# A change to a kernel

A Trainium2 kernel in Tile. Each change is traced through the code before it is run; then its result is given, and at the end why.

## The inputs

From the reference program:

~~~python
D_MODEL = 1024
BATCH = 1
SEQ = 4096
DEPTH = 1
CHUNK = 64
Q_BLOCK = 128
FOX_HEADS = 8
FOX_HEAD_DIM = 64
FOX_WIDTH = FOX_HEADS * FOX_HEAD_DIM
RET_HEADS = 4
RET_HEAD_DIM = 128
RET_WIDTH = RET_HEADS * RET_HEAD_DIM
D_MIX = FOX_WIDTH + RET_WIDTH
SPLIT_SIZES = [FOX_WIDTH, FOX_WIDTH, FOX_WIDTH, FOX_WIDTH, FOX_HEADS, RET_WIDTH, RET_WIDTH, RET_WIDTH, RET_WIDTH]
D_IN = sum(SPLIT_SIZES)
ROPE_BASE = 10000.0
NORM_EPS = 1e-6
GN_EPS = 1e-5
kernel_name = "hybrid_fox_retention_block"
_drawn_inputs = setup_inputs
def setup_inputs(seed: int = 0) -> dict:
    key = jax.random.key(seed)
    kx, kg1, kin, kfb, kout, kg2 = jax.random.split(key, 6)
    x = jax.random.normal(kx, (BATCH, SEQ, D_MODEL), jnp.float32)
    pre_norm_gain = 1.0 + 0.02 * jax.random.normal(kg1, (DEPTH, D_MODEL), jnp.float32)
    w_in = jax.random.normal(kin, (DEPTH, D_MODEL, D_IN), jnp.float32) * (D_MODEL ** -0.5)
    fox_forget_bias = jnp.linspace(1.0, 6.0, FOX_HEADS, dtype=jnp.float32)[None, :] + 0.01 * jax.random.normal(kfb, (DEPTH, FOX_HEADS), jnp.float32)
    w_out = jax.random.normal(kout, (DEPTH, D_MIX, D_MODEL), jnp.float32) * (D_MIX ** -0.5)
    post_norm_gain = 1.0 + 0.02 * jax.random.normal(kg2, (DEPTH, D_MODEL), jnp.float32)
    return {"x": x, "pre_norm_gain": pre_norm_gain, "w_in": w_in, "fox_forget_bias": fox_forget_bias, "w_out": w_out, "post_norm_gain": post_norm_gain}
def setup_inputs(seed=0):
    import zlib
    import numpy as np
    out = dict(_drawn_inputs(seed))
    spreads = {}
    factors = {}
    for name, (base, spread) in spreads.items():
        noise = np.random.default_rng([zlib.crc32(name.encode()), seed]).standard_normal(out[name].shape)
        drawn = base * np.exp(spread * noise) if base else spread * noise
        out[name] = __import__('jax').numpy.asarray(drawn.astype(out[name].dtype))
    for name, factor in factors.items():
        out[name] = (out[name] * factor).astype(out[name].dtype)
    return out
~~~

## The kernel

This version passes the check below.

~~~python
import math
from contextlib import ExitStack
import concourse.bass as bass
import concourse.tile as tile
from concourse import mybir
from concourse._compat import with_exitstack
F32 = mybir.dt.float32
F32R = mybir.dt.float32r
F16 = mybir.dt.float16
BF16 = mybir.dt.bfloat16
AF = mybir.ActivationFunctionType
ALU = mybir.AluOpType
AX = mybir.AxisListType
D = 1024
KT = 8
FH = 8
RH = 4
NEG = -1.0e30
NORM_EPS = 1e-6
GN_EPS = 1e-5
PSHIFT = 24.0
PASSES = ((0, 0), (0, 1), (1, 0))
COST_MM = 216.0
PLO_POOL = (1,)
@with_exitstack
def kernel_body(
    ctx: ExitStack,
    tc: tile.TileContext,
    x: bass.AP,
    pre_gain: bass.AP,
    w_in: bass.AP,
    fbias: bass.AP,
    w_out: bass.AP,
    post_gain: bass.AP,
    rope: bass.AP,
    cst: bass.AP,
    chunk_decay,
    out: bass.AP,
):
    nc = tc.nc
    S = x.shape[1]
    NT = S // 128
    NB = S // 512
    x2 = x[0]
    w2 = w_in[0]
    wo2 = w_out[0]
    out2 = out[0]
    KC = max(8, NB + 1)
    BUFS = dict(w=8, xt=8, kc=KC, vt=KC, s4=5, xq=4, lq=2, s2=9, z1=5, pf=2, ph=5, pl=5, sm=13, cc=2, st=2, mx=2, pv=2, gen=2)
    sbp = ctx.enter_context(tc.tile_pool(name="sbp", bufs=1))
    psp = ctx.enter_context(tc.tile_pool(name="psp", bufs=1, space=bass.MemoryType.PSUM))
    drp = ctx.enter_context(tc.tile_pool(name="drp", bufs=1, space=bass.MemoryType.DRAM))
    cnt = [0]
    def SB(tag, shape, dt=F32):
        cnt[0] += 1
        return sbp.tile(shape, dt, tag=tag, name=f"{tag}_{cnt[0]}", bufs=BUFS.get(tag, 1))
    def PS(tag):
        cnt[0] += 1
        return psp.tile([128, 512], F32, tag=tag, name=f"{tag}_{cnt[0]}", bufs=BUFS[tag])
    def DR(name, shape, dt=F32):
        return drp.tile(shape, dt, tag=name, name=name)
    def f32(ap):
        return ap.bitcast(F32)
    def mm(o, lhsT, rhs, start, stop):
        nc.tensor.matmul(out=o, lhsT=lhsT, rhs=rhs, start=start, stop=stop, skip_group_check=True)
    def dma(o, i):
        nc.sync.dma_start(out=o, in_=i)
    chains = []
    def spawn(gen):
        if next(gen, None) is not None:
            chains.append(gen)
    def tick():
        for c in list(chains):
            if next(c, None) is None:
                chains.remove(c)
    def flush():
        while chains:
            tick()
    def tt(o, a, b, op):
        nc.vector.tensor_tensor(out=o, in0=a, in1=b, op=op)
    def ts(o, a, s1, s2, op0, op1):
        nc.vector.tensor_scalar(out=o, in0=a, scalar1=s1, scalar2=s2, op0=op0, op1=op1)
    def stt(o, a, s, b, op0, op1):
        nc.vector.scalar_tensor_tensor(out=o, in0=a, scalar=s, in1=b, op0=op0, op1=op1)
    XT = DR("XT", [NB, KT, 128, 2, 512])
    QL = [DR(f"QL{h}", [2, 64, S]) for h in range(FH)]
    KL = [DR(f"KL{h}", [2, 64, S]) for h in range(FH)]
    CK = DR("CK", [3, FH, S])
    ZO = DR("ZO", [3, 512])
    VD = [DR(f"VD{g}", [4, 128, NT, 129], F16) for g in range(2)]
    ZD = [DR(f"ZD{g}", [4, 128, NT, 64]) for g in range(2)]
    MX = [DR(f"MX{b}", [KT, 128, 4, 128]) for b in range(NB)]
    NC1 = 256 + RH * 128 + 2 * RH
    csb = SB("csb", [128, NC1])
    tri = csb[:, 0:128]
    idf = csb[:, 128:256]
    dpt = csb[:, 256 : 256 + RH * 128].rearrange("p (h i) -> p h i", h=RH)
    kdec = csb[:, 256 + RH * 128 : 256 + RH * 128 + RH]
    epsp = csb[:, 256 + RH * 128 + RH : NC1]
    idb = SB("idb", [128, 128], BF16)
    maskT = SB("maskT", [128, 128], BF16)
    maskM = SB("maskM", [128, 128], BF16)
    gain = SB("gain", [128, KT])
    fbb = SB("fbb", [128, FH])
    wff = SB("wff", [128, KT, FH])
    nhalf = SB("nhalf", [128, 4])
    onesr = SB("onesr", [1, 128])
    vsc = [SB(f"vsc{g}", [128, 2]) for g in range(2)]
    state = [SB(f"state{h}", [128, 5, 128]) for h in range(2)]
    def setup():
        dma(gain, pre_gain[0].rearrange("(k p) -> p k", p=128))
        dma(csb, cst[:, 0:NC1])
    def setup2():
        dma(wff, w2[:, 2048 : 2048 + FH].rearrange("(k p) e -> p k e", p=128))
        dma(fbb, fbias[0:1, :].to_broadcast([128, FH]))
        nc.vector.memset(nhalf, -0.5)
        nc.vector.memset(onesr, 1.0)
        mk = SB("s2", [128, 2, 128])
        dma(mk, cst[:, NC1 : NC1 + 256].rearrange("p (a i) -> p a i", a=2))
        zo = SB("s2", [3, 512])
        nc.vector.memset(zo, 1.0)
        nc.vector.memset(zo[0:1], 0.0)
        dma(ZO, zo)
        on = SB("s2", [FH, 512])
        nc.vector.memset(on, 1.0)
        for b in range(NB):
            dma(CK[0, :, b * 512 : (b + 1) * 512], on)
        nc.vector.tensor_copy(out=idb, in_=idf)
        nc.vector.tensor_copy(out=maskT, in_=mk[:, 0, :])
        nc.vector.tensor_copy(out=maskM, in_=mk[:, 1, :])
    def w_raw(g, k):
        raw = SB("s4" if g else "kc", [128, 4, 256])
        if g < 4:
            base = 0 if g < 2 else 2048 + FH
            src = w2[k * 128 : (k + 1) * 128, base : base + 2048].rearrange("p (s c) -> p s c", s=4)
            dma(raw, src[:, :, (g % 2) * 256 : (g % 2) * 256 + 256])
        else:
            dma(raw, wo2[k * 128 : (k + 1) * 128, :].rearrange("p (s c) -> p s c", s=4))
        return raw
    def w_split(g, k, raw):
        wt = SB("w", [128, 2, 1024 + FH], F32R)
        r = raw.rearrange("p s c -> p (s c)")
        if g == 4:
            nc.scalar.copy(out=wt[:, 0, 0:1024], in_=r)
            tt(wt[:, 1, 0:1024], r, f32(wt[:, 0, 0:1024]), ALU.subtract)
            return wt
        if g == 0:
            parts = [(r[:, 0:768], 0, 768), (wff[:, k, :], 768, 776), (r[:, 768:1024], 776, 1032)]
        else:
            parts = [(r, 0, 1024)]
        gk = gain[:, k : k + 1]
        for src, a, b in parts:
            nc.scalar.activation(out=wt[:, 0, a:b], in_=src, func=AF.Copy, scale=gk)
            stt(wt[:, 1, a:b], src, gk, f32(wt[:, 0, a:b]), ALU.mult, ALU.subtract)
        return wt
    def v_scale(g, W):
        mk = SB("sm", [128, KT])
        for k in range(KT):
            nc.vector.tensor_reduce(out=mk[:, k : k + 1], in_=f32(W[k][:, 0, 512:768]), axis=AX.X, op=ALU.max, apply_absolute_value=True)
        m1 = SB("sm", [128, 1])
        nc.vector.tensor_reduce(out=m1, in_=mk, axis=AX.X, op=ALU.max)
        p = PS("gen")
        nc.tensor.transpose(p[0:1, 0:128], m1, idf)
        m2 = SB("sm", [1, 1])
        nc.vector.tensor_reduce(out=m2, in_=p[0:1, 0:128], axis=AX.X, op=ALU.max)
        ts(m2, m2, 1e-30, 1.0 / 32.0, ALU.max, ALU.mult)
        p2 = PS("gen")
        mm(p2[:, 0:1], onesr, m2, True, True)
        nc.vector.tensor_copy(out=vsc[g][:, 1:2], in_=p2[:, 0:1])
        nc.vector.reciprocal(out=vsc[g][:, 0:1], in_=vsc[g][:, 1:2])
        ts(vsc[g][:, 0:1], vsc[g][:, 0:1], 0.5, None, ALU.mult, ALU.bypass)
    def a_load(b, i):
        xs = []
        for t in (2 * i, 2 * i + 1):
            xt_ = SB("s4", [128, D])
            dma(xt_, x2[b * 512 + t * 128 : b * 512 + (t + 1) * 128, :])
            xs.append(xt_)
        return xs
    def ptt(o, a, b, op):
        nc.gpsimd.tensor_tensor(out=o, in0=a, in1=b, op=op)
    def rstd_of(ss, n, scale, eps):
        v, r, a = (SB("sm", [128, 4])[:, 0:n] for _ in range(3))
        nc.gpsimd.tensor_scalar(out=v, in0=ss[:, 0:n], scalar1=scale, scalar2=eps, op0=ALU.mult, op1=ALU.add)
        ptt(r, v, nhalf[:, 0:n], ALU.pow)
        ptt(a, r, r, ALU.mult)
        ptt(a, a, v, ALU.mult)
        nc.gpsimd.tensor_scalar(out=a, in0=a, scalar1=-0.5, scalar2=1.5, op0=ALU.mult, op1=ALU.add)
        ptt(r, r, a, ALU.mult)
        return r
    def a_norm(xs):
        ss = SB("sm", [128, 4])
        for t in range(2):
            junk = SB("s2", [128, D], BF16)
            nc.scalar.activation(out=junk, in_=xs[t], func=AF.Square, accum_out=ss[:, t : t + 1])
            yield 1
        r = rstd_of(ss, 2, 1.0 / D, NORM_EPS)
        yield 1
        yield 1
        for t in range(2):
            ts(xs[t], xs[t], r[:, t : t + 1], None, ALU.mult, ALU.bypass)
            yield 1
    def split_bank(p, o):
        nc.scalar.copy(out=o[:, 0, :], in_=p)
        tt(o[:, 1, :], p, f32(o[:, 0, :]), ALU.subtract)
    def a_k(b, xs, i, k, X):
        if i == 0:
            X.append(SB("xt" if b % 2 == 0 else "kc", [128, 2, 512], F32R))
        o = X[k]
        p = PS("gen")
        for t in range(2):
            nc.tensor.transpose(p[:, t * 128 : (t + 1) * 128], xs[t][:, k * 128 : (k + 1) * 128], idf)
        sl = slice(i * 256, i * 256 + 256)
        nc.scalar.copy(out=o[:, 0, sl], in_=p[:, 0:256])
        yield 1
        tt(o[:, 1, sl], p[:, 0:256], f32(o[:, 0, sl]), ALU.subtract)
        if i == 1:
            for _ in range(3):
                yield 1
            dma(XT[b, k], f32(o))
    def xt_load(b, k):
        o = SB("xt", [128, 2, 512], F32R)
        dma(f32(o), XT[b, k])
        return o
    def unit(outs, lhs, rhss):
        for k in range(KT):
            for i, (pw, px) in enumerate(PASSES):
                for o, r in zip(outs, rhss):
                    mm(o, lhs(k, pw, px), r(k, pw, px), k == 0 and i == 0, k == KT - 1 and i == 2)
            yield k
    def unit_T(W, X, col, p):
        return unit([p], lambda k, pw, px: W[k][:, pw, col : col + 128], [lambda k, pw, px: X[k][:, px, :]])
    def unit_N(W, X, t, cols, ps):
        return unit(
            ps,
            lambda k, pw, px: X[k][:, px, t * 128 : (t + 1) * 128],
            [lambda k, pw, px, c=c: W[k][:, pw, c[0] : c[1]] for c in cols],
        )
    def evac_qk(p, g, b, j):
        ih = 1 if j < 2 else 0
        if g == 0:
            hi, lo = SB("xq", [128, 512], F32R), SB("lq", [128, 512], F32R)
        else:
            st = SB("s4", [128, 2, 512], F32R)
            hi, lo = st[:, ih, :], st[:, 1 - ih, :]
        nc.scalar.copy(out=hi, in_=p)
        yield 1
        tt(lo, p, f32(hi), ALU.subtract)
        for _ in range(3):
            yield 1
        dst = QL if j < 2 else KL
        sl = slice(b * 512, (b + 1) * 512)
        for a in range(2):
            h = 4 * g + 2 * (j % 2) + a
            ps = slice(a * 64, (a + 1) * 64)
            if g == 0:
                dma(dst[h][ih, :, sl], f32(hi[ps]))
                dma(dst[h][1 - ih, :, sl], f32(lo[ps]))
            else:
                dma(dst[h][:, :, sl].rearrange("w p t -> p w t"), f32(st[ps]))
    def fox_stage():
        vst = SB("s4", [128, 4, 4, 129], F16)
        nc.gpsimd.memset(vst[:, :, :, 64:65], 1.0)
        return vst, [None]
    def evac_vz(pv_, pz, g, b, t, vst, zst, pf_=None, ff=None):
        if t % 2 == 0:
            zst[0] = SB("s2", [128, 4, 2, 64])
        zs = zst[0]
        f = vsc[g][:, 0:1]
        pvh = pv_.rearrange("p (h d) -> p h d", h=4)
        nc.scalar.activation(out=vst[:, :, t, 0:64], in_=pvh, func=AF.Copy, scale=f)
        th = SB("z1", [128, 256])
        nc.scalar.activation(out=th, in_=pz, func=AF.Tanh, scale=0.5)
        if pf_ is not None:
            tt(ff[:, t, :], pf_, fbb, ALU.add)
        yield 1
        stt(vst[:, :, t, 65:129], pvh, f, vst[:, :, t, 0:64], ALU.mult, ALU.subtract)
        stt(zs[:, :, t % 2, :], th.rearrange("p (h d) -> p h d", h=4), 1.0, pz.rearrange("p (h d) -> p h d", h=4), ALU.add, ALU.mult)
        for _ in range(3):
            yield 1
        if t % 2:
            dma(ZD[g][:, :, 4 * b + t - 1 : 4 * b + t + 1, :].rearrange("h p t d -> p h (t d)"), zs.rearrange("p h t d -> p h (t d)"))
        if t == 3:
            dma(VD[g][:, :, 4 * b : 4 * b + 4, :].rearrange("h p t d -> p h (t d)"), vst.rearrange("p h t d -> p h (t d)"))
    def forget_block(b, ff):
        n = 4 * FH
        f = ff.rearrange("p t h -> p (t h)")
        a = SB("sm", [128, n])
        e = SB("sm", [128, n])
        y = SB("sm", [128, n])
        q = SB("sm", [128, n])
        y2 = SB("sm", [128, n])
        yield 1
        yield 1
        stt(a, f, -1.0, f, ALU.mult, ALU.min)
        yield 1
        nc.scalar.activation(out=e, in_=a, func=AF.Exp)
        yield 1
        ts(y, e, 2.0, None, ALU.add, ALU.bypass)
        yield 1
        nc.vector.reciprocal(out=y, in_=y)
        yield 1
        tt(y, y, e, ALU.mult)
        yield 1
        tt(y2, y, y, ALU.mult)
        yield 1
        ts(q, y2, 1.0 / 17.0, None, ALU.mult, ALU.bypass)
        for c in (15.0, 13.0, 11.0, 9.0, 7.0, 5.0, 3.0):
            yield 1
            stt(q, q, 1.0 / c, y2, ALU.add, ALU.mult)
        yield 1
        stt(q, q, 1.0, y, ALU.add, ALU.mult)
        ts(a, f, 0.0, None, ALU.min, ALU.bypass)
        yield 1
        lf = SB("sm", [128, 4, FH])
        stt(lf.rearrange("p t h -> p (t h)"), q, -2.0, a, ALU.mult, ALU.add)
        yield 1
        yield 1
        p = PS("gen")
        for t in range(4):
            mm(p[0:FH, t * 128 : (t + 1) * 128], lf[:, t, :], tri, t == 0, t == 3)
        yield 1
        c = SB("s2", [FH, 512])
        carry = carries[-1]
        for t in range(4):
            sl = slice(t * 128, (t + 1) * 128)
            if t == 0 and carry is None:
                nc.vector.tensor_copy(out=c[:, sl], in_=p[0:FH, sl])
            else:
                prev = carry[:, 511:512] if t == 0 else c[:, t * 128 - 1 : t * 128]
                ts(c[:, sl], p[0:FH, sl], prev, None, ALU.add, ALU.bypass)
            yield 1
        carries.append(c)
        hi, lo = SB("xq", [FH, 512], F32R), SB("lq", [FH, 512], F32R)
        nc.scalar.activation(out=hi, in_=c, func=AF.Copy, scale=-8.0)
        yield 1
        stt(lo, c, -8.0, f32(hi), ALU.mult, ALU.subtract)
        for _ in range(3):
            yield 1
        dma(CK[1, :, b * 512 : (b + 1) * 512], f32(hi))
        dma(CK[2, :, b * 512 : (b + 1) * 512], f32(lo))
    carries = [None]
    def phase_f0():
        setup()
        xa = a_load(0, 0)
        raws = [w_raw(0, 0)]
        xb = a_load(0, 1)
        raws.append(w_raw(0, 1))
        setup2()
        spawn(a_norm(xa))
        flush()
        W = []
        X = []
        for k in range(KT):
            W.append(w_split(0, k, raws[k]))
            if k + 2 < KT:
                raws.append(w_raw(0, k + 2))
            spawn(a_k(0, xa, 0, k, X))
            tick()
        spawn(a_norm(xb))
        flush()
        for k in range(KT):
            spawn(a_k(0, xb, 1, k, X))
            tick()
        v_scale(0, W)
        for b in range(NB):
            more = b + 1 < NB
            nX = []
            todo = []
            if more:
                xa = a_load(b + 1, 0)
                xb = a_load(b + 1, 1)
                todo = [(xa, 0, k) for k in range(KT)] + [(xb, 1, k) for k in range(KT)]
            ff = SB("sm", [128, 4, FH])
            ticks = [0]
            def f0_tick(last_k=None):
                ticks[0] += 1
                n = ticks[0]
                tick()
                if more:
                    if n == 9:
                        spawn(a_norm(xa))
                    if n == 18:
                        spawn(a_norm(xb))
                    if n >= 28 and n % 2 == 0 and todo:
                        xs, i, k = todo.pop(0)
                        spawn(a_k(b + 1, xs, i, k, nX))
            for j in range(4):
                p = PS("st")
                for k in unit_T(W, X, j * 128, p):
                    f0_tick()
                spawn(evac_qk(p, 0, b, j))
            vst, zst = fox_stage()
            for t in range(4):
                pa = PS("mx")
                pb = PS("pv")
                last = not more and t == 3
                for k in unit_N(W, X, t, ((512, 776), (776, 1032)), [pa[:, 0:264], pb[:, 0:256]]):
                    f0_tick()
                    if last:
                        f1.pre(k)
                spawn(evac_vz(pa[:, 0:256], pb[:, 0:256], 0, b, t, vst, zst, pa[:, 256:264], ff))
            assert not todo
            spawn(forget_block(b, ff))
            X = nX
        flush()
    class Group:
        def __init__(self, g):
            self.g = g
            self.W, self.X, self.raws = [], [], []
            self.done = 0
        def pre(self, k):
            self.raws.append(w_raw(self.g, k))
            if k >= 1:
                self.W.append(w_split(self.g, k - 1, self.raws[k - 1]))
            if self.g < 4:
                self.X.append(xt_load(0, k))
        def finish_pre(self):
            for k in (KT - 1,):
                self.W.append(w_split(self.g, k, self.raws[k]))
    f1, r0, r1, og = Group(1), Group(2), Group(3), Group(4)
    nxt_group = {1: r0, 2: r1, 3: og}
    def group_blocks(G):
        X = G.X
        for b in range(NB):
            nX = []
            def hook(k, b=b, nX=nX):
                if b + 1 < NB:
                    nX.append(xt_load(b + 1, k))
                else:
                    nxt_group[G.g].pre(k)
            yield b, X, hook
            G.done = b + 1
            X = nX
    def fill_f1():
        G = f1
        G.finish_pre()
        W = G.W
        yield 10000.0
        v_scale(1, W)
        for b, X, hook in group_blocks(G):
            for j in range(4):
                p = PS("gen")
                for k in unit_T(W, X, j * 128, p):
                    yield 3 * COST_MM
                spawn(evac_qk(p, 1, b, j))
            vst, zst = fox_stage()
            for t in range(4):
                p = PS("gen")
                for k in unit_N(W, X, t, ((512, 1024),), [p]):
                    if t == 3:
                        hook(k)
                    yield 3 * COST_MM
                spawn(evac_vz(p[:, 0:256], p[:, 256:512], 1, b, t, vst, zst))
    def rope_evac(p, rp, o):
        t2 = SB("s2", [128, 512])
        tt(o, p, rp[:, 0, :], ALU.mult)
        yield 1
        tt(t2[0:64], p[64:128], rp[0:64, 1, :], ALU.mult)
        yield 1
        tt(t2[64:128], p[0:64], rp[64:128, 1, :], ALU.mult)
        yield 1
        tt(o, o, t2, ALU.add)
    def group_norm(o, b, h, zz):
        o3 = o.rearrange("p (c i) -> p c i", c=4)
        mv = SB("sm", [128, 4, 2])
        bs = SB("sm", [128, 4, 6])
        yield 1
        for c in range(4):
            nc.vector.bn_stats(out=bs[:, c, :], in_=o3[:, c, :])
            if c % 2:
                yield 1
        for c in range(4):
            nc.vector.bn_aggr(out=mv[:, c, :], in_=bs[:, c, :])
        yield 1
        r = rstd_of(mv[:, :, 1], 4, 1.0, epsp[:, h : h + 1])
        for _ in range(3):
            yield 1
        for c in range(4):
            ts(o3[:, c, :], o3[:, c, :], mv[:, c, 0:1], r[:, c : c + 1], ALU.subtract, ALU.mult)
            if c % 2:
                yield 1
        stt(o3, o3, 0.5, zz, ALU.mult, ALU.mult)
        yield 1
        yield 1
        dma(MX[b][4 + h], o3)
    def retention(b, g, hh, qT, kT, vt, zt):
        h = 2 * (g - 2) + hh
        cd = chunk_decay[h]
        cs = [slice(c * 128, (c + 1) * 128) for c in range(4)]
        vh = slice(hh * 128, (hh + 1) * 128)
        pt = PS("gen")
        for c in range(4):
            nc.tensor.transpose(pt[:, cs[c]], kT[:, cs[c]], idf)
        yield 4 * 109
        kd = SB("s2", [128, 512])
        nc.scalar.activation(out=kd, in_=pt, func=AF.Copy, scale=kdec[:, h : h + 1])
        yield 0
        psc = PS("gen")
        for c in range(4):
            mm(psc[:, cs[c]], kT[:, cs[c]], qT[:, cs[c]], c == 0, c == 3)
        yield 4 * 218
        sT = SB("s2", [128, 512])
        tt(
            sT.rearrange("p (c i) -> p c i", c=4),
            psc.rearrange("p (c i) -> p c i", c=4),
            dpt[:, h : h + 1, :].to_broadcast([128, 4, 128]),
            ALU.mult,
        )
        yield 0
        pu = PS("gen")
        for c in range(4):
            mm(pu[:, cs[c]], kd[:, cs[c]], vt[:, c, vh], c == 0, c == 3)
        yield 4 * 218
        sa = state[hh]
        sl5 = [(4 * b + c) % 5 for c in range(5)]
        if b == 0:
            nc.vector.memset(sa[:, 0, :], 0.0)
        for c in range(4):
            stt(sa[:, sl5[c + 1], :], sa[:, sl5[c], :], cd, pu[:, cs[c]], ALU.mult, ALU.add)
        yield 0
        po = PS("gen")
        for c in range(4):
            mm(po[:, cs[c]], sT[:, cs[c]], vt[:, c, vh], c == 0, False)
            mm(po[:, cs[c]], qT[:, cs[c]], sa[:, sl5[c], :], False, c == 3)
        yield 8 * 218
        o = SB("s2", [128, 512])
        nc.scalar.copy(out=o, in_=po)
        spawn(group_norm(o, b, h, zt[:, :, vh]))
        yield 0
    def evac_r(p, t, vt, zt):
        nc.scalar.copy(out=vt[:, t, :], in_=p[:, 0:256])
        th = SB("z1", [128, 256])
        nc.scalar.activation(out=th, in_=p[:, 256:512], func=AF.Tanh, scale=0.5)
        yield 1
        stt(zt[:, t, :], th, 1.0, p[:, 256:512], ALU.add, ALU.mult)
    def fill_r(G):
        g = G.g
        G.finish_pre()
        W = G.W
        yield 10000.0
        rets = []
        def pump(k):
            if k not in (3, 4, 6, 7):
                return 0
            while rets:
                c = next(rets[0], None)
                if c is not None:
                    return c
                rets.pop(0)
            return 0
        for b, X, hook in group_blocks(G):
            vt = SB("s4", [128, 4, 256])
            zt = SB("s4", [128, 4, 256])
            for t in range(4):
                p = PS("gen")
                for k in unit_N(W, X, t, ((512, 1024),), [p]):
                    yield 3 * COST_MM + pump(k)
                spawn(evac_r(p, t, vt, zt))
                if t == 2:
                    rp = SB("s4", [128, 2, 512])
                    dma(rp, rope[b])
            for hh in range(2):
                qk = []
                for j in (hh, 2 + hh):
                    p = PS("gen")
                    for k in unit_T(W, X, j * 128, p):
                        if j == 3:
                            hook(k)
                        yield 3 * COST_MM + pump(k)
                    o = SB("s2", [128, 512])
                    spawn(rope_evac(p, rp, o))
                    qk.append(o)
                rets.append(retention(b, g, hh, qk[0], qk[1], vt, zt))
        for _ in range(3):
            yield 1000.0
        while rets:
            yield 1000.0 + pump(3)
    items = [(h, qb) for h in range(FH) for qb in range(NB)]
    attn_done = {}
    chunks = {}
    chunk_list = [(h, c) for h in range(FH) for c in range(NB)]
    need_f1 = [lambda n: None]
    def load_chunk(h, c):
        if h >= 4:
            need_f1[0](c + 1)
        kc = SB("kc", [128, 2, 512], F32R)
        sl = slice(c * 512, (c + 1) * 512)
        dma(f32(kc[:, 0, :]), KL[h].rearrange("w p t -> (w p) t")[:, sl])
        dma(f32(kc[0:3, 1, :]), CK[:, h, sl])
        dma(f32(kc[3:67, 1, :]), KL[h][0, :, sl])
        vt = SB("vt", [128, 4, 129], F16)
        dma(vt, VD[h // 4][h % 4, :, 4 * c : 4 * c + 4, :])
        chunks[h, c] = (kc, vt)
    xqs = {}
    lqs = {}
    def load_x(n):
        if n >= len(items):
            return
        h, qb = items[n]
        if h >= 4:
            need_f1[0](qb + 1)
        xq = SB("xq", [128, 512], F32R)
        sl = slice(qb * 512, (qb + 1) * 512)
        dma(f32(xq[0:3, :]), ZO)
        dma(f32(xq[3:67, :]), QL[h][1, :, sl])
        xqs[n] = xq
    def load_lq(n):
        if n >= len(items):
            return
        h, qb = items[n]
        lq = SB("lq", [128, 512], F32R)
        dma(f32(lq), QL[h].rearrange("w p t -> (w p) t")[:, qb * 512 : (qb + 1) * 512])
        z = SB("z1", [128, 4, 64])
        dma(z, ZD[h // 4][h % 4, :, 4 * qb : 4 * qb + 4, :])
        lqs[n] = (lq, z)
    def max_tiles(n):
        if n >= len(items):
            return
        h, qb = items[n]
        xq = xqs[n]
        mrow = SB("mrow", [128, 4, NB])
        for t in range(4):
            for c in range(qb + 1):
                kc, _ = chunks[h, c]
                diag = c == qb
                w = 128 * (t + 1) if diag else 512
                wm = max(w, 256)
                p = PS("mx")
                mm(p[:, 0:wm], xq[0:67, t * 128 : (t + 1) * 128], kc[0:67, 1, 0:wm], True, not diag)
                if diag:
                    mm(p[:, w - 128 : w], idb, maskM, False, True)
                nc.vector.tensor_reduce(out=mrow[:, t, c : c + 1], in_=p[:, 0:w], axis=AX.X, op=ALU.max)
                yield 1
        spawn(max_row(xq, mrow, qb))
    def max_row(xq, mrow, qb):
        m4 = SB("sm", [128, 4])
        nc.vector.tensor_reduce(out=m4, in_=mrow[:, :, 0 : qb + 1], axis=AX.X, op=ALU.max, negate=True)
        yield 1
        p = PS("mx")
        for t in range(4):
            nc.tensor.transpose(p[0:1, t * 128 : (t + 1) * 128], m4[:, t : t + 1], idf)
        yield 1
        ts(xq[0:1, :], p[0:1, :], PSHIFT, None, ALU.add, ALU.bypass)
    def drain(gen):
        for _ in gen:
            pass
    def attention():
        for i in range(min(len(chunk_list), BUFS["kc"])):
            load_chunk(*chunk_list[i])
        cpos = [BUFS["kc"]]
        for n in range(4):
            load_x(n)
        for n in range(2):
            load_lq(n)
        drain(max_tiles(0))
        drain(max_tiles(1))
        flush()
        pvq = []
        LAG = 3
        def plo(kt):
            return nc.gpsimd.tensor_tensor if PLO_POOL[kt % len(PLO_POOL)] else nc.vector.tensor_tensor
        def emit_pv():
            it, kt, i, ph, pl, first, last = pvq.pop(0)
            h, qb = items[it["n"]]
            _, vt = chunks_use[it["n"], kt]
            if first:
                it["acc"] = [PS("pv"), PS("pv")]
            for t in range(max(0, i), 4):
                a = it["acc"][t // 2]
                o = (t % 2) * 256
                sl = slice(t * 128, (t + 1) * 128)
                v = vt[:, kt % 4, :]
                mm(a[:, o : o + 129], ph[:, sl], v, first and t % 2 == 0, False)
                mm(a[:, o : o + 65], pl[:, sl], v[:, 0:65], False, i == t)
            if qb == NB - 1 and kt % 4 == 3 and cpos[0] < len(chunk_list):
                load_chunk(*chunk_list[cpos[0]])
                cpos[0] += 1
            if i == 1 or last:
                b = 0 if i == 1 else 1
                if b == 0:
                    it["ac"] = SB("s2", [128, 4, 129])
                nc.scalar.copy(
                    out=it["ac"][:, 2 * b : 2 * b + 2, :],
                    in_=it["acc"][b].rearrange("p (t d) -> p t d", t=2)[:, :, 0:129],
                )
            if last:
                spawn(finish_item(it))
        def finish_item(it):
            h, qb = items[it["n"]]
            ac = it["ac"]
            z = it["z"]
            rec = SB("sm", [128, 4, 1])
            o = ac[:, :, 0:64]
            yield 1
            nc.vector.reciprocal(out=rec, in_=ac[:, :, 64:65])
            tt(o, o, ac[:, :, 65:129], ALU.add)
            yield 1
            ts(rec, rec, vsc[h // 4][:, 1:2], None, ALU.mult, ALU.bypass)
            tt(o, o, z, ALU.mult)
            yield 1
            tt(o, o, rec.to_broadcast([128, 4, 64]), ALU.mult)
            for _ in range(3):
                yield 1
            dma(MX[qb][h // 2][:, :, (h % 2) * 64 : (h % 2) * 64 + 64], o)
            attn_done[h, qb] = True
        chunks_use = {}
        for n, (h, qb) in enumerate(items):
            xq = xqs.pop(n)
            lq, z = lqs.pop(n)
            it = dict(n=n, z=z)
            mg = max_tiles(n + 2)
            nm = 4 * (items[n + 2][1] + 1) + 1 if n + 2 < len(items) else 0
            steps = 4 * (qb + 1)
            em = 0
            for kt in range(steps):
                c, kk = kt // 4, kt % 4
                kc, vt = chunks[h, c]
                chunks_use[n, kt] = (kc, vt)
                i = kt - 4 * qb
                q0 = max(0, i) * 128
                qm = min(q0, 256)
                st = PS("st")
                mm(st[:, qm:512], kc[0:67, 1, kk * 128 : (kk + 1) * 128], xq[0:67, qm:512], True, False)
                mm(st[:, qm:512], kc[:, 0, kk * 128 : (kk + 1) * 128], lq[:, qm:512], False, i < 0)
                if i >= 0:
                    mm(st[:, q0 : q0 + 128], idb, maskT, False, True)
                pf = SB("pf", [128, 512])
                ph = SB("ph", [128, 512], F16)
                pl = SB("pl", [128, 512], F16)
                nc.scalar.activation(out=pf[:, q0:512], in_=st[:, q0:512], func=AF.Exp, scale=0.125)
                nc.scalar.activation(out=ph[:, q0:512], in_=st[:, q0:512], func=AF.Exp, scale=0.125)
                plo(kt)(out=pl[:, q0:512], in0=pf[:, q0:512], in1=ph[:, q0:512], op=ALU.subtract)
                pvq.append((it, kt, i, ph, pl, kt == 0, kt == steps - 1))
                tgt = (nm * (kt + 1)) // steps
                while em < tgt:
                    em += 1
                    next(mg, None)
                if len(pvq) > LAG:
                    emit_pv()
                yield 1000.0 * (512 - q0) / 512
            drain(mg)
            load_x(n + 4)
            load_lq(n + 2)
        while pvq:
            emit_pv()
    def fill_o():
        G = og
        G.finish_pre()
        W = G.W
        gb = SB("s4", [128, D])
        dma(gb, post_gain[0:1, :].to_broadcast([128, D]))
        yield 10000.0
        banks = [0]
        def bank():
            banks[0] += 1
            return PS("gen" if attn_alive[0] else ("gen", "st", "mx")[banks[0] % 3])
        def prep(n):
            b, t = n // 4, n % 4
            mxt = SB("s4", [128, KT, 128])
            dma(mxt, MX[b][:, :, t, :].rearrange("e p d -> p e d"))
            X = []
            yield 0
            for half in range(2):
                p = bank()
                for e in range(4):
                    nc.tensor.transpose(p[:, e * 128 : (e + 1) * 128], mxt[:, half * 4 + e, :], idf)
                o = SB("xt", [128, 2, 512], F32R)
                split_bank(p, o)
                X += [o[:, :, e * 128 : (e + 1) * 128] for e in range(4)]
                yield 440
            Xs[n] = X
        def o_half(p, y, ss, hf, gb):
            junk = SB("s2", [128, 512], BF16)
            nc.scalar.activation(out=junk, in_=p, func=AF.Square, accum_out=ss[:, hf : hf + 1])
            tt(y[:, hf * 512 : (hf + 1) * 512], p, gb[:, hf * 512 : (hf + 1) * 512], ALU.mult)
            yield 1
        def o_final(y, ss, xr, r0_):
            yield 1
            ptt(ss[:, 2:3], ss[:, 0:1], ss[:, 1:2], ALU.add)
            r = rstd_of(ss[:, 2:3], 1, 1.0 / D, NORM_EPS)
            for _ in range(3):
                yield 1
            stt(y, y, r[:, 0:1], xr, ALU.mult, ALU.add)
            yield 1
            dma(out2[r0_ : r0_ + 128, :], y)
        Xs = {}
        for n in range(NT):
            b, t = n // 4, n % 4
            if n == 0 or (n not in preps):
                preps[n] = None
                while not all((h, b) in attn_done for h in range(FH)):
                    yield -1
                flush()
                yield from prep(n)
            r0_ = n * 128
            tag = "s4" if attn_alive[0] else "kc"
            xr = SB(tag, [128, D])
            dma(xr, x2[r0_ : r0_ + 128, :])
            y = SB(tag, [128, D])
            ss = SB("sm", [128, 4])
            X = Xs.pop(n)
            nxt = None
            for hf in range(2):
                p = bank()
                if n + 1 < NT and nxt is None and all((h, (n + 1) // 4) in attn_done for h in range(FH)):
                    flush()
                    preps[n + 1] = nxt = prep(n + 1)
                    next(nxt)
                for k in unit(
                    [p],
                    lambda k, pw, px: X[k][:, px, :],
                    [lambda k, pw, px: W[k][:, pw, hf * 512 : (hf + 1) * 512]],
                ):
                    yield 3 * COST_MM
                    if hf == 1 and nxt is not None and k in (1, 4):
                        yield next(nxt)
                spawn(o_half(p, y, ss, hf, gb))
            if nxt is not None:
                for c in nxt:
                    yield c
            spawn(o_final(y, ss, xr, r0_))
        flush()
    preps = {}
    attn_alive = [True]
    def fillers():
        yield from fill_f1()
        yield from fill_r(r0)
        yield from fill_r(r1)
        yield from fill_o()
    with tc.manual_schedule():
        phase_f0()
        fg = fillers()
        alive = [True]
        def step_fill():
            try:
                tick()
                return next(fg)
            except StopIteration:
                alive[0] = False
                return -1
        def need(n):
            while f1.done < n and alive[0]:
                step_fill()
            flush()
        need_f1[0] = need
        RATIO = 1.18
        credit = 0.0
        for c in attention():
            tick()
            credit = min(credit + c * RATIO, 4000.0)
            while credit > 0 and alive[0]:
                u = step_fill()
                if u < 0:
                    break
                credit -= u
        attn_alive[0] = False
        flush()
        while alive[0]:
            if step_fill() < 0 and alive[0]:
                raise RuntimeError("the filler is blocked")
def _constants(S):
    import numpy as np
    half = 64
    f = np.float32
    inv = (f(1.0) / (f(10000.0) ** (np.arange(half, dtype=f) / f(half)))).astype(f)
    ang = (np.arange(S, dtype=f)[:, None] * inv[None, :]).astype(f)
    cos = np.cos(ang.astype(np.float64)).astype(f).T
    sin = np.sin(ang.astype(np.float64)).astype(f).T
    tab = np.stack([np.concatenate([cos, cos], 0), np.concatenate([-sin, sin], 0)], 0)
    rope = np.ascontiguousarray(tab.reshape(2, 128, S // 512, 512).transpose(2, 1, 0, 3))
    lg = np.log1p(-np.exp(np.linspace(math.log(1.0 / 32), math.log(1.0 / 512), RH)))
    dk = 128.0 ** -0.5
    i = np.arange(128)
    ii, jj = i[None, :], i[:, None]
    tri = (jj <= ii).astype(f)
    mT = np.where(jj > ii, f(NEG), f(0.0)).astype(f)
    parts = [tri, np.eye(128, dtype=f)]
    for h in range(RH):
        same = (ii // 64) == (jj // 64)
        earlier = (jj // 64) < (ii // 64)
        dist = np.where(same, np.abs(ii - jj), ii - jj)
        d = np.where(same | earlier, np.exp(lg[h] * dist), 0.0)
        parts.append((d * np.exp(-lg[h] * (ii + 1.0)) * dk).astype(f))
    parts.append(np.stack([np.exp(lg[h] * (127.0 - i)) * dk for h in range(RH)], 1).astype(f))
    parts.append(np.stack([GN_EPS * np.exp(-2.0 * lg[h] * (i + 1.0)) for h in range(RH)], 1).astype(f))
    parts += [mT, np.ascontiguousarray(mT.T)]
    cst = np.ascontiguousarray(np.concatenate(parts, 1))
    return rope, cst, [float(np.exp(lg[h] * 128.0)) for h in range(RH)]
_INS = ["x", "pre_norm_gain", "w_in", "fox_forget_bias", "w_out", "post_norm_gain"]
def kernel(**inputs):
    import numpy as _np
    import concourse.bacc as _bacc
    import concourse.tile as _tile
    from concourse import mybir as _mybir
    from concourse.bass_utils import run_bass_kernel_spmd as _run
    nc = _bacc.Bacc("TRN2", target_bir_lowering=False, num_devices=1, dynamic_dma_scratch_size=1024)
    arrays, args = {}, []
    shape = inputs["x"].shape
    rope, cst, decay = _constants(shape[1])
    named = [(n, inputs[n]) for n in _INS] + [("rope", rope), ("cst", cst)]
    for name, a in named:
        a = _np.ascontiguousarray(a)
        arrays[f"in_{name}_dram"] = a
        args.append(nc.dram_tensor(f"in_{name}_dram", a.shape, _mybir.dt.from_np(a.dtype), kind="ExternalInput").ap())
    out = nc.dram_tensor("out_0_dram", shape, _mybir.dt.from_np(_np.dtype("float32")), kind="ExternalOutput").ap()
    with _tile.TileContext(nc) as tc:
        kernel_body(tc, *args, decay, out)
    r = _run(nc, [arrays], core_ids=[0])
    return r.results[0]["out_0_dram"]
~~~

## The check

Each version is built for the chip and then run in the instruction-level simulator with its race detector on. The run must end, and the outputs must be finite and agree with the reference within bounds. A version can fail by a data race, a semaphore race, a deadlock, NaN or inf, wrong values, a read of memory that it has not written, or a refusal by the build. The simulator fills memory that was never written with NaN and refuses most reads of bytes that still belong to an earlier tile. Tile gives a tile its slot at its first write; tiles of one tag take their slots in the order in which the code first writes them, while other ready work may be reordered; a deadlock over slots is found when the kernel is built.

## Change 1, to the kernel above

~~~diff
--- before.py
+++ after.py
@@ -102,7 +102,6 @@
     maskM = SB("maskM", [128, 128], BF16)
     gain = SB("gain", [128, KT])
     fbb = SB("fbb", [128, FH])
-    wff = SB("wff", [128, KT, FH])
     nhalf = SB("nhalf", [128, 4])
     onesr = SB("onesr", [1, 128])
     vsc = [SB(f"vsc{g}", [128, 2]) for g in range(2)]
@@ -111,7 +110,6 @@
         dma(gain, pre_gain[0].rearrange("(k p) -> p k", p=128))
         dma(csb, cst[:, 0:NC1])
     def setup2():
-        dma(wff, w2[:, 2048 : 2048 + FH].rearrange("(k p) e -> p k e", p=128))
         dma(fbb, fbias[0:1, :].to_broadcast([128, FH]))
         nc.vector.memset(nhalf, -0.5)
         nc.vector.memset(onesr, 1.0)
@@ -129,50 +127,62 @@
         nc.vector.tensor_copy(out=maskT, in_=mk[:, 0, :])
         nc.vector.tensor_copy(out=maskM, in_=mk[:, 1, :])
     def w_raw(g, k):
-        raw = SB("s4" if g else "kc", [128, 4, 256])
-        if g < 4:
-            base = 0 if g < 2 else 2048 + FH
-            src = w2[k * 128 : (k + 1) * 128, base : base + 2048].rearrange("p (s c) -> p s c", s=4)
-            dma(raw, src[:, :, (g % 2) * 256 : (g % 2) * 256 + 256])
+        rows = slice(k * 128, (k + 1) * 128)
+        raw = SB("s4", [128, 1024 + (FH if g == 0 else 0)])
+        if g == 4:
+            dma(raw, wo2[rows, :])
+            return raw
+        base = 0 if g < 2 else 2048 + FH
+        src = w2[rows, base : base + 2048].rearrange("p (s c) -> p s c", s=4)[:, :, (g % 2) * 256 : (g % 2) * 256 + 256]
+        if g == 0:
+            dma(raw[:, 0:768].rearrange("p (s c) -> p s c", s=3), src[:, 0:3])
+            dma(raw[:, 768:776], w2[rows, 2048 : 2048 + FH])
+            dma(raw[:, 776:1032], src[:, 3])
         else:
-            dma(raw, wo2[k * 128 : (k + 1) * 128, :].rearrange("p (s c) -> p s c", s=4))
+            dma(raw.rearrange("p (s c) -> p s c", s=4), src)
         return raw
     def w_split(g, k, raw):
         wt = SB("w", [128, 2, 1024 + FH], F32R)
-        r = raw.rearrange("p s c -> p (s c)")
+        n = raw.shape[1]
+        hi, lo = wt[:, 0, 0:n], wt[:, 1, 0:n]
         if g == 4:
-            nc.scalar.copy(out=wt[:, 0, 0:1024], in_=r)
-            tt(wt[:, 1, 0:1024], r, f32(wt[:, 0, 0:1024]), ALU.subtract)
-            return wt
-        if g == 0:
-            parts = [(r[:, 0:768], 0, 768), (wff[:, k, :], 768, 776), (r[:, 768:1024], 776, 1032)]
+            nc.scalar.copy(out=hi, in_=raw)
+            tt(lo, raw, f32(hi), ALU.subtract)
         else:
-            parts = [(r, 0, 1024)]
-        gk = gain[:, k : k + 1]
-        for src, a, b in parts:
-            nc.scalar.activation(out=wt[:, 0, a:b], in_=src, func=AF.Copy, scale=gk)
-            stt(wt[:, 1, a:b], src, gk, f32(wt[:, 0, a:b]), ALU.mult, ALU.subtract)
+            gk = gain[:, k : k + 1]
+            nc.scalar.activation(out=hi, in_=raw, func=AF.Copy, scale=gk)
+            stt(lo, raw, gk, f32(hi), ALU.mult, ALU.subtract)
         return wt
     def v_scale(g, W):
         mk = SB("sm", [128, KT])
         for k in range(KT):
             nc.vector.tensor_reduce(out=mk[:, k : k + 1], in_=f32(W[k][:, 0, 512:768]), axis=AX.X, op=ALU.max, apply_absolute_value=True)
+            yield 1
         m1 = SB("sm", [128, 1])
         nc.vector.tensor_reduce(out=m1, in_=mk, axis=AX.X, op=ALU.max)
-        p = PS("gen")
+        for _ in range(3):
+            yield 1
+        p = PS("mx")
         nc.tensor.transpose(p[0:1, 0:128], m1, idf)
         m2 = SB("sm", [1, 1])
+        yield 1
         nc.vector.tensor_reduce(out=m2, in_=p[0:1, 0:128], axis=AX.X, op=ALU.max)
+        yield 1
         ts(m2, m2, 1e-30, 1.0 / 32.0, ALU.max, ALU.mult)
-        p2 = PS("gen")
+        for _ in range(3):
+            yield 1
+        p2 = PS("mx")
         mm(p2[:, 0:1], onesr, m2, True, True)
+        yield 1
         nc.vector.tensor_copy(out=vsc[g][:, 1:2], in_=p2[:, 0:1])
+        yield 1
         nc.vector.reciprocal(out=vsc[g][:, 0:1], in_=vsc[g][:, 1:2])
+        yield 1
         ts(vsc[g][:, 0:1], vsc[g][:, 0:1], 0.5, None, ALU.mult, ALU.bypass)
-    def a_load(b, i):
+    def a_load(b, n0, n1, tag="s4"):
         xs = []
-        for t in (2 * i, 2 * i + 1):
-            xt_ = SB("s4", [128, D])
+        for t in range(n0, n1):
+            xt_ = SB(tag, [128, D])
             dma(xt_, x2[b * 512 + t * 128 : b * 512 + (t + 1) * 128, :])
             xs.append(xt_)
         return xs
@@ -188,32 +198,34 @@
         ptt(r, r, a, ALU.mult)
         return r
     def a_norm(xs):
+        n = len(xs)
         ss = SB("sm", [128, 4])
-        for t in range(2):
+        for t in range(n):
             junk = SB("s2", [128, D], BF16)
             nc.scalar.activation(out=junk, in_=xs[t], func=AF.Square, accum_out=ss[:, t : t + 1])
             yield 1
-        r = rstd_of(ss, 2, 1.0 / D, NORM_EPS)
-        yield 1
-        yield 1
-        for t in range(2):
+        r = rstd_of(ss, n, 1.0 / D, NORM_EPS)
+        yield 1
+        yield 1
+        for t in range(n):
             ts(xs[t], xs[t], r[:, t : t + 1], None, ALU.mult, ALU.bypass)
             yield 1
     def split_bank(p, o):
         nc.scalar.copy(out=o[:, 0, :], in_=p)
         tt(o[:, 1, :], p, f32(o[:, 0, :]), ALU.subtract)
-    def a_k(b, xs, i, k, X):
-        if i == 0:
-            X.append(SB("xt" if b % 2 == 0 else "kc", [128, 2, 512], F32R))
+    def a_k(b, xs, t0, k, X):
+        if t0 == 0:
+            X.append(SB("kc" if b % 2 == 0 else "xt", [128, 2, 512], F32R))
         o = X[k]
+        n = len(xs)
         p = PS("gen")
-        for t in range(2):
+        for t in range(n):
             nc.tensor.transpose(p[:, t * 128 : (t + 1) * 128], xs[t][:, k * 128 : (k + 1) * 128], idf)
-        sl = slice(i * 256, i * 256 + 256)
-        nc.scalar.copy(out=o[:, 0, sl], in_=p[:, 0:256])
-        yield 1
-        tt(o[:, 1, sl], p[:, 0:256], f32(o[:, 0, sl]), ALU.subtract)
-        if i == 1:
+        sl = slice(t0 * 128, (t0 + n) * 128)
+        nc.scalar.copy(out=o[:, 0, sl], in_=p[:, 0 : n * 128])
+        yield 1
+        tt(o[:, 1, sl], p[:, 0 : n * 128], f32(o[:, 0, sl]), ALU.subtract)
+        if t0 + n == 4:
             for _ in range(3):
                 yield 1
             dma(XT[b, k], f32(o))
@@ -341,55 +353,61 @@
     carries = [None]
     def phase_f0():
         setup()
-        xa = a_load(0, 0)
-        raws = [w_raw(0, 0)]
-        xb = a_load(0, 1)
-        raws.append(w_raw(0, 1))
+        xs = a_load(0, 0, 4, "xt")
+        raws = [w_raw(0, 0), w_raw(0, 1)]
         setup2()
-        spawn(a_norm(xa))
+        spawn(a_norm(xs))
         flush()
         W = []
         X = []
+        banks = [PS("st"), PS("st"), PS("mx"), PS("mx")]
+        units = []
         for k in range(KT):
             W.append(w_split(0, k, raws[k]))
             if k + 2 < KT:
                 raws.append(w_raw(0, k + 2))
-            spawn(a_k(0, xa, 0, k, X))
+            spawn(a_k(0, xs, 0, k, X))
             tick()
-        spawn(a_norm(xb))
-        flush()
-        for k in range(KT):
-            spawn(a_k(0, xb, 1, k, X))
+            if k == 0:
+                units = [unit_T(W, X, j * 128, banks[j]) for j in range(4)]
+            for u in units:
+                next(u)
+        for j in range(4):
+            spawn(evac_qk(banks[j], 0, 0, j))
             tick()
-        v_scale(0, W)
+        spawn(v_scale(0, W))
         for b in range(NB):
             more = b + 1 < NB
             nX = []
             todo = []
             if more:
-                xa = a_load(b + 1, 0)
-                xb = a_load(b + 1, 1)
-                todo = [(xa, 0, k) for k in range(KT)] + [(xb, 1, k) for k in range(KT)]
+                xa = a_load(b + 1, 0, 2)
+                xb = a_load(b + 1, 2, 4)
+                todo = [(xa, 0, k) for k in range(KT)] + [(xb, 2, k) for k in range(KT)]
             ff = SB("sm", [128, 4, FH])
-            ticks = [0]
-            def f0_tick(last_k=None):
+            ticks = [0 if b else 16]
+            def f0_tick():
                 ticks[0] += 1
                 n = ticks[0]
                 tick()
                 if more:
-                    if n == 9:
+                    if n == 9 or (b == 0 and n == 17):
                         spawn(a_norm(xa))
                     if n == 18:
                         spawn(a_norm(xb))
-                    if n >= 28 and n % 2 == 0 and todo:
-                        xs, i, k = todo.pop(0)
-                        spawn(a_k(b + 1, xs, i, k, nX))
-            for j in range(4):
-                p = PS("st")
-                for k in unit_T(W, X, j * 128, p):
-                    f0_tick()
-                spawn(evac_qk(p, 0, b, j))
+                    if n >= 28 and (n % 2 == 0 or b == 0) and todo:
+                        xs, t0, k = todo.pop(0)
+                        spawn(a_k(b + 1, xs, t0, k, nX))
+            if b:
+                for j in range(4):
+                    p = PS("st")
+                    for k in unit_T(W, X, j * 128, p):
+                        f0_tick()
+                    spawn(evac_qk(p, 0, b, j))
             vst, zst = fox_stage()
+            if not more:
+                flush()
+                attn_prologue()
             for t in range(4):
                 pa = PS("mx")
                 pb = PS("pv")
@@ -436,7 +454,7 @@
         G.finish_pre()
         W = G.W
         yield 10000.0
-        v_scale(1, W)
+        spawn(v_scale(1, W))
         for b, X, hook in group_blocks(G):
             for j in range(4):
                 p = PS("gen")
@@ -635,7 +653,8 @@
     def max_row(xq, mrow, qb):
         m4 = SB("sm", [128, 4])
         nc.vector.tensor_reduce(out=m4, in_=mrow[:, :, 0 : qb + 1], axis=AX.X, op=ALU.max, negate=True)
-        yield 1
+        for _ in range(3):
+            yield 1
         p = PS("mx")
         for t in range(4):
             nc.tensor.transpose(p[0:1, t * 128 : (t + 1) * 128], m4[:, t : t + 1], idf)
@@ -644,10 +663,16 @@
     def drain(gen):
         for _ in gen:
             pass
+    cpos = [0]
+    def attn_prologue():
+        if NB > 2:
+            for i in range(NB - 2):
+                load_chunk(*chunk_list[i])
+            cpos[0] = NB - 2
     def attention():
-        for i in range(min(len(chunk_list), BUFS["kc"])):
-            load_chunk(*chunk_list[i])
-        cpos = [BUFS["kc"]]
+        while cpos[0] < min(len(chunk_list), BUFS["kc"]):
+            load_chunk(*chunk_list[cpos[0]])
+            cpos[0] += 1
         for n in range(4):
             load_x(n)
         for n in range(2):
@@ -670,8 +695,12 @@
                 o = (t % 2) * 256
                 sl = slice(t * 128, (t + 1) * 128)
                 v = vt[:, kt % 4, :]
-                mm(a[:, o : o + 129], ph[:, sl], v, first and t % 2 == 0, False)
-                mm(a[:, o : o + 65], pl[:, sl], v[:, 0:65], False, i == t)
+                if first and t % 2 == 0:
+                    mm(a[:, o : o + 129], ph[:, sl], v, True, False)
+                    mm(a[:, o : o + 65], pl[:, sl], v[:, 0:65], False, i == t)
+                else:
+                    mm(a[:, o : o + 65], pl[:, sl], v[:, 0:65], False, False)
+                    mm(a[:, o : o + 129], ph[:, sl], v, False, i == t)
             if qb == NB - 1 and kt % 4 == 3 and cpos[0] < len(chunk_list):
                 load_chunk(*chunk_list[cpos[0]])
                 cpos[0] += 1
@@ -735,7 +764,8 @@
                 while em < tgt:
                     em += 1
                     next(mg, None)
-                if len(pvq) > LAG:
+                if kt % 2 and len(pvq) > LAG:
+                    emit_pv()
                     emit_pv()
                 yield 1000.0 * (512 - q0) / 512
             drain(mg)
@@ -754,12 +784,21 @@
         def bank():
             banks[0] += 1
             return PS("gen" if attn_alive[0] else ("gen", "st", "mx")[banks[0] % 3])
+        def load_mx(n):
+            mxt = SB("s4", [128, KT, 128])
+            dma(mxt, MX[n // 4][:, :, n % 4, :].rearrange("e p d -> p e d"))
+            mxs[n] = mxt
+        def ready(n):
+            return all((h, n // 4) in attn_done for h in range(FH))
+        def fetch(n):
+            while len(mxs) < 2 and mpos[0] < NT and mpos[0] <= n and ready(mpos[0]):
+                load_mx(mpos[0])
+                mpos[0] += 1
+        mxs = {}
+        mpos = [0]
         def prep(n):
-            b, t = n // 4, n % 4
-            mxt = SB("s4", [128, KT, 128])
-            dma(mxt, MX[b][:, :, t, :].rearrange("e p d -> p e d"))
+            mxt = mxs.pop(n)
             X = []
-            yield 0
             for half in range(2):
                 p = bank()
                 for e in range(4):
@@ -785,12 +824,12 @@
             dma(out2[r0_ : r0_ + 128, :], y)
         Xs = {}
         for n in range(NT):
-            b, t = n // 4, n % 4
-            if n == 0 or (n not in preps):
-                preps[n] = None
-                while not all((h, b) in attn_done for h in range(FH)):
+            if n not in Xs:
+                while not ready(n):
                     yield -1
                 flush()
+                fetch(n)
+                yield 4000.0
                 yield from prep(n)
             r0_ = n * 128
             tag = "s4" if attn_alive[0] else "kc"
@@ -802,25 +841,22 @@
             nxt = None
             for hf in range(2):
                 p = bank()
-                if n + 1 < NT and nxt is None and all((h, (n + 1) // 4) in attn_done for h in range(FH)):
-                    flush()
-                    preps[n + 1] = nxt = prep(n + 1)
-                    next(nxt)
+                fetch(n + 2)
+                if hf == 1 and n + 1 in mxs:
+                    nxt = prep(n + 1)
                 for k in unit(
                     [p],
                     lambda k, pw, px: X[k][:, px, :],
                     [lambda k, pw, px: W[k][:, pw, hf * 512 : (hf + 1) * 512]],
                 ):
                     yield 3 * COST_MM
-                    if hf == 1 and nxt is not None and k in (1, 4):
+                    if nxt is not None and k in (1, 4):
                         yield next(nxt)
                 spawn(o_half(p, y, ss, hf, gb))
             if nxt is not None:
-                for c in nxt:
-                    yield c
+                next(nxt, None)
             spawn(o_final(y, ss, xr, r0_))
         flush()
-    preps = {}
     attn_alive = [True]
     def fillers():
         yield from fill_f1()
~~~

### Trace

1. Hunks in order.
 - `wff` tile and its DMA are removed.
 - `w_raw` always takes tag `s4`, with a 1032-wide tile for g == 0 fed by three DMAs. `w_split` works on the whole width.
 - `v_scale` becomes a generator. Its two PSUM tiles move from `gen` to `mx`.
 - `a_load`, `a_norm`, `a_k` take tile ranges. X goes to `kc` for even b and `xt` for odd b.
 - `phase_f0` does block 0's four `unit_T` in banks `st`,`st`,`mx`,`mx` during weight loading, then `spawn(v_scale(0, W))`. `ticks` starts at 16 for b = 0. `attn_prologue()` runs in the last block.
 - `fill_f1` spawns `v_scale(1, W)`.
 - `max_row` gets more yields. `cpos` moves out of `attention`.
 - `emit_pv` reorders the ph/pl matmuls and is called in pairs.
 - `fill_o` loads `mxt` ahead through `fetch`.

2. Space for `s4`: the raw tile is 1032 × 4 = 4128 bytes per partition. The existing `vst` tile `[128, 4, 4, 129]` in F16 is 2064 × 2 = 4128 bytes under the same tag, so the slot does not grow. The `wff` removal frees 256 bytes.

3. Raw contents for g == 0: columns 0:768 are three sections, 768:776 the forget columns, 776:1032 the last section. `w_split` takes `n = raw.shape[1]` = 1032, and `wt` is `1024 + FH` = 1032 wide. The readers `(512, 776), (776, 1032)` match this layout.

4. Block 0 head. `a_load(0, 0, 4, "xt")` takes 4 of 8 `xt` slots at 4096 bytes each. For k = 0, `spawn(a_k)` transposes four 128-columns into one `gen` bank and copies hi; the following `tick()` writes lo; only then do the units run `next(u)`, reading `W[0]` and `X[0]`. Trip 7 is alike. Each unit yields eight times, so its stop matmul is issued on the eighth `next`. Each `evac_qk` copies at spawn, and the tick after it subtracts, so all four banks have been read before `spawn(v_scale(0, W))`.

5. `v_scale(0)` counted by resumptions. Step 1 (at spawn) reduces k = 0; steps 2 to 8 reduce k = 1..7. Step 9 reduces `m1`, and 10 and 11 are idle yields. Step 12 transposes into `p`, 13 reduces `m2`, 14 scales it, 15 and 16 are idle. Step 17 issues `mm(p2...)`, step 18 writes `vsc[g][:, 1:2]`, step 19 writes `vsc[g][:, 0:1]` by reciprocal, step 20 halves it.

6. Question: is `vsc[0][:, 0:1]` written before its first read? The first read is in `evac_vz`: `f = vsc[g][:, 0:1]` with `nc.scalar.activation(out=vst[:, :, t, 0:64], in_=pvh, func=AF.Copy, scale=f)`, executed at spawn, with no yield before it.
 Between `spawn(v_scale(0, W))` and that spawn at b = 0: `a_load` does not tick; `if b:` skips the four T units that in other blocks give 32 ticks; `fox_stage()` does not tick; `if not more: flush()` is false at NB = 8. Then t = 0's `unit_N` yields eight times, each with one `f0_tick()`, hence one `tick()`. That brings `v_scale` to step 9.
 So at t = 0 the activation is issued with only `m1` reduced. `vsc[0]` has had no write at all.

7. Check for another initialiser: `vsc = [SB(f"vsc{g}", [128, 2]) ...]` only makes the tile, and neither `setup` nor `setup2` touches it. The three statements in `v_scale` are its only writers. At t = 1, 16 ticks have passed, step 17, still before the write; the `stt` of t = 0, one tick into t = 1, reads it too. At t = 2, after 24 ticks, `v_scale` has finished. Block 0's tiles 0 and 1 thus read it too early. Tile derives its dependencies from the traced order, so a read issued before the write gets no wait for it; the later write merely has to follow the read.

8. The other spawn, `v_scale(1, W)` in `fill_f1`: 32 T-unit yields and 8 N-unit yields precede its first `evac_vz`, with a tick on every `step_fill`, so 20 steps are complete. That one closes.

9. A second place in the same stretch, the `mx` tag with two buffers. After tick 16, `p2` is live (copied at step 18), and `pa` of t = 1 is live until its `stt` at the next tick. Yet t = 2's first matmul into a third `mx` tile is written before that tick. Whether this stops depends on whether later DVE reads may pass the waiting matmul under `manual_schedule`; those reads do not depend on it. Left as a possible stall, later in program order than step 6.

10. Block 0 pacing: n runs 17..48; norms start at 17 and 18, and `todo` pops from 28, giving 21 chances for 16 entries. The xb norm, six resumptions, ends before 28. `assert not todo` holds.

11. `attn_prologue` at b = 7: X is in `xt`, while block 6's eight `kc` tiles are already read. Six chunks cover blocks 0..5, whose KL, CK and VD writes are all issued before `attn_prologue()`. `f1.pre(k)` reuses `xt` slots after X[k]'s last matmul at t = 3. No fault here.

12. `emit_pv`: with t odd, pl now comes first without `first_mm`. The Trainium skill's PSUM page says `first_mm` clears the bits across the whole 2 KiB bank in the written quadrants, and a matmul without it overwrites where the bit is clear. The even t's matmul, issued earlier, clears them; the odd half's pl overwrites columns o..o+64, then ph adds there and overwrites the rest. Pairing leaves at most 4 entries in `pvq` against 5 `ph`/`pl` buffers.

13. Weighing: step 6 is certain on every schedule, since the code itself issues the read before any writer. A NaN scale would be its consequence, and the possible `mx` stall comes later. The forecast is a read of memory never written, at `evac_vz` of block 0, t = 0.

Verdict before the run: it reads memory that it has not written, or goes out of bounds (chance of passing: 3 in 100).

### Result

The version read memory that it had not written, or went out of bounds.

~~~text
RuntimeError: Attempt to read data for sbuf tensor vsc0_9_102 (id: 14) accessed memory that's uninitialized
~~~

## Trying a fix

Step 6 of the trace found this fault. The message's tensor `vsc0_9_102` is the tile named `vsc0`, that is `vsc[0]`, and the refused read is likely the `scale=f` of block 0's first `evac_vz`. All of `v_scale(0, W)` has to be issued before that spawn.

~~~diff
--- before.py
+++ after.py
@@ -377,4 +377,5 @@
             tick()
         spawn(v_scale(0, W))
+        flush()
         for b in range(NB):
             more = b + 1 < NB
~~~

The `flush()` issues the remaining 19 of the 20 steps of `v_scale(0, W)` before the block loop, so both columns of `vsc[0]` are written first. Its two `mx` tiles are then read before any `pa`, which also removes step 9's stall. `ticks` still starts at 16, so the pops stay as counted. The first run stopped early, so a later fault in the prologue, `emit_pv` or `fill_o` could still show; the slots did pass the build. Chance of passing: 80 in 100.

The patched version passed the check.

The run confirms that `flush()` lets `vsc[0]` be written before its first read, and that no later fault follows; the patched version was not run on a chip. It cures the fault, but for block 0 the steps of `v_scale` are no longer interleaved with the first N units. The forecast's "also removes step 9's stall" is wrong: the build of the failing version had found no deadlock over slots, so there was none to remove. `fill_f1` needs no such line, by step 8.

## Why change 1 failed

The rule is in the check: a version can fail by a read of memory that it has not written, so the bytes that an instruction like this activation reads, its `scale` included, have to be written before it, and for a right value every write that the read is meant to see has to be issued first. Before the change `v_scale(0, W)` ran as a plain call before the block loop, which protected this read. A chip would be harmed too: the code issues the read before any writer, so V in block 0's tiles 0 and 1 would be scaled by leftover bytes (not run).

The trace in hindsight. The trace's forecast was right. Steps 5 and 6 decided it; both hold on a recount. Step 9 left a possible `mx` stall open, and the result closes it: a deadlock over slots is found when the kernel is built, and a simulator read error means that the build had finished without one. Step 13 was wrong to weigh the stall as coming later than the read: had there been such a deadlock, the build would have reported it before any read was simulated. The patched version keeps `p` and `p2` in `mx`, but for block 0 it issues their reads before the first `pa`, and it ran to the end.

To carry over. When a plain call becomes a generator advanced by ticks, count its steps up to the write of each result against the ticks granted before that result's first reader, especially in a first trip that skips a ticking loop.
